# A change to a kernel

A Trainium2 kernel in raw Bass. Each change is traced through the code before it is run; then its result is given, and at the end why.

## The inputs

From the reference program:

~~~python
D_MODEL = 1024
BATCH = 1
SEQ = 256
DEPTH = 1
CHUNK = 64
CONV_DIM = D_MODEL
CONV_WIDTH = 31
GLA_HEADS = 4
GLA_DK = D_MODEL // 2
GLA_DV = D_MODEL
GLA_HK = GLA_DK // GLA_HEADS
GLA_HV = GLA_DV // GLA_HEADS
GATE_RANK = 16
GATE_TAU = 16.0
N_GROUPS = 8
EXPERTS_PER_GROUP = 8
N_EXPERTS = N_GROUPS * EXPERTS_PER_GROUP
TOP_K = 2
D_EXPERT = D_MODEL // 2
MOE_BLOCK = 128
LN_EPS = 1e-5
RMS_EPS = 1e-6
DEEPNORM_ALPHA = (2.0 * DEPTH) ** 0.25
DEEPNORM_BETA = (8.0 * DEPTH) ** -0.25
IN_SPLITS = (CONV_DIM, CONV_DIM, GLA_DK, GLA_DK, GLA_DV, GLA_DV, GATE_RANK, D_MODEL, D_MODEL)
D_IN_PROJ = sum(IN_SPLITS)
N_BRANCH = 4
BRANCH_W = D_MODEL // N_BRANCH
NEG_BIG = -1e30
LOG_FLOOR = 1e-30
HG_HEADS = 4
HG_DK = 128
HG_DV = BRANCH_W // HG_HEADS
POOL_WINDOWS = (2, 4, 8, 16)
POOL_GROUP = BRANCH_W // len(POOL_WINDOWS)
SA_HEADS = 4
SA_DH = BRANCH_W // SA_HEADS
IDX_HEADS = 8
IDX_DH = 64
TOPK_MAX = 256
Q_BLOCK = 128
N_MEM = 256
MEM_HEADS = 4
N_IN = sum(SPLIT_SIZES)
def setup_inputs(seed=0):
    out = dict(first_inputs(seed))
    for name, value in second_inputs(seed + 1).items():
        if name != "x":
            out[name + "_2"] = value
    return out
def setup_inputs(seed=0):
    import zlib
    import numpy as np
    out = dict(_drawn_inputs(seed))
    spreads = {}
    factors = {'b_in': 2.784,
     'conv_b': 3.034,
     'conv_ln_b': 4.501,
     'b_conv_out': 3.788,
     'b_gate_up': 2.757,
     'gla_norm_g': 2.8,
     'b_router_group': 5.668,
     'b_router_expert': 5.751,
     'norm_mem_2': 4.41}
    for name, (base, spread) in spreads.items():
        noise = np.random.default_rng([zlib.crc32(name.encode()), seed]).standard_normal(out[name].shape)
        drawn = base * np.exp(spread * noise) if base else spread * noise
        out[name] = __import__('jax').numpy.asarray(drawn.astype(out[name].dtype))
    for name, factor in factors.items():
        out[name] = (out[name] * factor).astype(out[name].dtype)
    return out
~~~

## The kernel

This version passes the check below. Parts that the changes do not touch are left out, as marked.

~~~python
from contextlib import ExitStack
import numpy as np
import concourse.bass as bass
from concourse import mybir
F32 = mybir.dt.float32
F32R = mybir.dt.float32r
I32 = mybir.dt.int32
ALU = mybir.AluOpType
ACT = mybir.ActivationFunctionType
AX = mybir.AxisListType.X
P = 128
T = 256
TT = T // P
D = 1024
DT = D // P
CHUNK = 64
NC = T // CHUNK
# ... lines 18 to 20 left out
GDK, GDV, RANK = 512, 1024, 16
NG, EPG, NE = 8, 8, 64
# ... lines 23 to 28 left out
HH, HDV = 4, 64
# ... lines 30 to 32 left out
FT = FF // P
# ... lines 34 to 38 left out
SHARED_COLS = 8 * 2048 + (RING - RING2) * SLOT_COLS
# ... lines 40 to 52 left out
CONST_SIZES = dict(ident=P, after=P, before=P, ones=P, j1024=P, j256=P, j64=P, chunk_of=2,
# ... lines 54 to 57 left out
    at, out = 0, {}
# ... lines 59 to 66 left out
CON, NCON = columns(CONST_SIZES)
# ... lines 68 to 72 left out
    put = lambda n, v: c.__setitem__((slice(None), slice(CON[n][0], sum(CON[n]))), v)
# ... lines 74 to 100 left out
    def __init__(self, sem, name):
        self.full = [sem(f"{name}_full{b}") for b in range(8)]
        self.free = [sem(f"{name}_free{b}") for b in range(8)]
        self.uses, self.place, self.turn = [0] * 8, {}, 0
    def take(self, pe, group):
        b = self.turn % 8
        self.turn += 1
        if self.uses[b]:
            pe.wait_ge(self.free[b], self.uses[b])
        self.uses[b] += 1
        self.place[group] = (b, self.uses[b])
        return b
    def wait_full(self, eng, group):
        b, n = self.place[group]
        eng.wait_ge(self.full[b], n)
        return b
    def wait_read(self, eng, group):
        b, n = self.place[group]
        eng.wait_ge(self.free[b], n)
# ... lines 120 to 122 left out
    def __init__(self, sem, name, slabs, places):
        self.slabs, self.places, self.last_group = slabs, dict(zip(slabs, places)), {}
        self.landed = {s: sem(f"{name}_landed{s}") for s in sorted(set(places))}
        self.count, self.before, last = {}, {}, {}
        for s, place in zip(slabs, places):
            self.before[s] = last.get(place)
            before = self.count[last[place]] if place in last else 0
            self.count[s] = before + 16 * (2 if s.startswith("br") else 0 if s == "a0" else 1)
            last[place] = s
    def wait_landed(self, pe, slab):
        pe.wait_ge(self.landed[self.slot(slab)], self.count[slab])
        return self.slot(slab)
    def slot(self, slab):
        return self.places[slab]
    def load(self, sp, banks, slab, dst, src):
        self.wait_free(sp, banks, slab)
        sp.dma_start(dst, src).then_inc(self.landed[self.slot(slab)], 16)
# ... lines 140 to 143 left out
    def __init__(self, eng):
        self.eng, self.count = eng, {}
    def done(self, ins, sem):
        ins.then_inc(sem, 1)
        self.count[sem.name] = self.count.get(sem.name, 0) + 1
        self.eng.wait_ge(sem, self.count[sem.name])
# ... lines 150 to 157 left out
IN_SLABS = ["g0", "a1", "g1", "k", "v0", "v1", "q", "r0", "r1", "ga0", "ga1", "gb0", "gb1"]
# ... lines 159 to 164 left out
class Chip:
    def __init__(self, nc, ctx, d):
        self.nc, self.ctx, self.d = nc, ctx, d
        self.names, self.lines = {}, {}
        sb = lambda name, cols, dt=F32: ctx.enter_context(nc.sbuf_tensor(name, [P, cols], dt))
        with nc.sbuf_tensor("shared", [P, SHARED_COLS], F32) as self.shared:
            pass
        self.parts_of = sb("parts", SHARED_COLS, F32R)
# ... lines 173 to 179 stand in the diff
        self.small = sb("small", GH * NC + GH)
        with nc.sbuf_tensor("rowbuf", [P, DT * T], F32) as self.rowbuf:
            pass
        self.rowbuf_parts = sb("rowbuf_parts", DT * T, F32R)
        self.stats = sb("stats", NSTAT)
        self.rounds_int = sb("rounds_int", 1, I32)
        self.psum = ctx.enter_context(nc.psum_tensor("psum", [P, 8, 512], F32))
        self.banks1 = self.banks2 = Banks(self.sem, "bank")
        self.ring1 = Ring(self.sem, "ring1", SLABS1, [(RING1_FIRST + i) % RING2 for i in range(len(SLABS1))])
        self.ring2 = Ring(self.sem, "ring2", SLABS2, PLACES2)
        self.ring2.before["ff1"] = "o0"
    def sem(self, name):
        if name not in self.names:
            self.names[name] = self.ctx.enter_context(self.nc.semaphore(name))
        return self.names[name]
    def line(self, name, eng):
        return self.lines.setdefault(name, Line(eng))
    def A(self, slot, cols=2048, at=0):
        if slot >= 4:
            a = (slot - 4) * 2048 + at
# ... lines 200 to 205 stand in the diff
        if at >= RING2 * SLOT_COLS:
            a = at - RING2 * SLOT_COLS + 8 * 2048
            return self.shared[:, a:a + cols]
        return self.ring[:, at:at + cols]
    def tiles(self, slot, n, w=T, at=0):
        return self.A(slot, n * w, at).rearrange("p (k t) -> p k t", k=n)
    def c(self, name):
        a, n = CON[name]
        return self.con[:, a:a + n]
# ... lines 215 to 217 left out
    def v(self, name, i=0, n=1):
        a = VEC[name][0] + i
        return self.vec[:, a:a + n]
    def row(self, name, at=0, n=None):
# ... lines 222 to 227 left out
        place = dict(b_out=(self.arena, 2 * 2048 + D), ln1_g=(self.arena, 3 * 2048), ln1_b=(self.arena, 3 * 2048 + D),
                     ln2_g=(self.rowbuf, 0), ln2_b=(self.rowbuf, D), n_mix_post=(self.arena, 3 * 2048),
                     n_ffn_pre=(self.arena, 3 * 2048 + D), n_ffn_post=(self.rowbuf, 0))
        buf, at = place[name]
# ... lines 232 to 238 left out
    def f_low(self, rows=RANK):
# ... lines 240 to 248 left out
    def slab(self, slot, k=DT):
        return self.ring_cols(slot * SLOT_COLS, SLOT_COLS).rearrange("p (k n) -> p k n", k=k)
def pe_group(K, pe, banks, group, weights, acts, out=(slice(0, P), slice(0, T)), bias=None):
    b = banks.take(pe, group)
    o = K.psum[out[0], b, out[1]]
    n = len(weights)
    for k in range(n):
        m = pe.matmul(o, weights[k], acts[k], start=(k == 0), stop=(k == n - 1 and bias is None))
    if bias is not None:
        m = pe.matmul(o, K.con[32:33, CON["ones"][0]:CON["ones"][0] + P], bias, start=False, stop=True)
    m.then_inc(banks.full[b], 1)
def ps_cols(K, b, n):
    return K.psum[:, b, 0:n]
def keep_clocked(K, pe, banks, group, n):
    b = banks.take(pe, group)
    for _ in range(n):
        m = pe.matmul(K.psum[:, b, 0:T], K.c("ident"), K.con[:, CON["after"][0]:CON["after"][0] + T], start=True, stop=True)
    m.then_inc(banks.full[b], 1)
    pe.drain().then_inc(banks.free[b], 1)
def pe_slab_tiles(K, pe, banks, ring, slab, groups, acts, first=0, last=True):
    w = K.slab(ring.wait_landed(pe, slab))
    for m, group in enumerate(groups):
        c = (first + m) * P
        pe_group(K, pe, banks, group, [w[:, k, c:c + P] for k in range(DT)], [acts[:, k, :] for k in range(DT)])
    if last:
        ring.last_group[slab] = groups[-1]
# ... lines 275 to 280 left out
def turn_rows(K, pe, banks, name, rows, t, halves=(0, 1)):
    for half in halves:
# ... lines 283 to 301 left out
        ins = line.eng.tensor_tensor(x[:, m, :], x[:, m, :], K.psum[:, b, 0:T], ALU.subtract)
# ... lines 303 to 307 left out
def three_passes(pe, out, w, x, start, stop):
    pe.matmul(out, w[0], x[0], start=start, stop=False)
    pe.matmul(out, w[0], x[1], start=False, stop=False)
    return pe.matmul(out, w[1], x[0], start=False, stop=stop)
def act_std(K, line, banks, group, out, eps):
    b = banks.wait_full(line.eng, group)
    line.read(line.eng.activation(out, K.psum[:, b, 0:T], ACT.Sqrt, bias=K.c(eps)), banks, group)
def dve_rstd(K, line, banks, group, out):
    banks.wait_read(line.eng, group)
    line.done(line.eng.reciprocal(out, out), K.sem("dve_steps"))
def wide(ap, n):
    p, w = ap.shape
    return ap.unsqueeze(1).to_broadcast([p, n, w])
def upad(K):
    return K.arena[:, 2048:2048 + DT * (T + PAD)].rearrange("p (k t) -> p k t", k=DT)
class InSplit:
    SLABS = ["g0", "a1", "g1", "k", "v0", "v1", "q", "r0", "r1", "ga0", "ga1"]
    ROWS = ("k", "v0", "v1")
    BUFS = 3
    def __init__(self, K):
        self.K = K
        self.x = [K.parts(s).rearrange("p (k t) -> p k t", k=DT) for s in (11, 15)]
        self.units = 4 * len(self.SLABS)
    def unit(self, slab):
        return 4 * self.SLABS.index(slab)
    def part(self, n, low):
        k = 2 if self.SLABS[n // 4] in self.ROWS else DT
        return self.K.parts(12 + n % self.BUFS, 1024, 1024 * low).rearrange("p (k n) -> p k n", k=k)
    def source(self, eng, n):
        slab, i = self.SLABS[n // 4], n % 4
        w = self.K.slab(self.K.ring1.wait_landed(eng, slab))
        return w[:, 2 * i:2 * i + 2, :] if slab in self.ROWS else w[:, :, i * P:(i + 1) * P]
    def wait_read(self, eng, n):
        slab, i = self.SLABS[n // 4], n % 4
        if slab not in self.ROWS:
            name = slab[:-1] if slab[-1] in "01" else slab
            self.K.banks1.wait_full(eng, f"{name}{i + (4 if slab[-1] == '1' else 0)}")
        elif i == 3:
            self.K.banks1.wait_full(eng, f"{slab}_{TT - 1}")
        else:
            eng.wait_ge(self.K.sem("rows_read"), 3 * self.ROWS.index(slab) + i + 1)
    def high(self, L, n):
        src = self.source(L.eng, n)
        if n >= self.BUFS:
            self.wait_read(L.eng, n - self.BUFS)
        L.done(L.eng.activation(self.part(n, 0), src, ACT.Copy), self.K.sem("in_high"))
    def low(self, L, n):
        src = self.source(L.eng, n)
        L.eng.wait_ge(self.K.sem("in_high"), n + 1)
        L.done(L.eng.tensor_tensor(self.part(n, 1), src, self.part(n, 0).bitcast(F32), ALU.subtract),
# ... lines 358 to 363 stand in the diff
    tiles = lambda name, a, n: [f"{name}{m}" for m in range(a, a + n)]
    q = K.tiles(5, GH)
# ... lines 366 to 381 left out
    def slab_tiles(slab, name, a, some=range(4)):
# ... lines 383 to 391 left out
    for slab, name, a in (("g0", "g", 0), ("a1", "a", 4), ("g1", "g", 4)):
# ... lines 393 to 466 left out
    for pair in range(2):
# ... lines 468 to 473 left out
        m.then_inc(B.full[b], 1)
    slab_tiles("ga1", "ga", 4)
    pe.drain().then_inc(S("moe_read0"), FREED)
# ... lines 477 to 483 left out
    pe_group(K, pe, B, "conv_mean", [K.c("j1024")] * DT, [conv[:, j, :] for j in range(DT)])
    pe_slab_tiles(K, pe, B, R, "go1", tiles("go", 4, 2), y, last=False)
# ... lines 486 to 518 stand in the diff
    def logits(t, half):
        group = f"logits{t}"
        b = B.place[group][0] if half else B.take(pe, group)
        B.wait_read(pe, f"turn_x{t}_{half}")
        for k in range(4 * half, 4 * half + 4):
            m = pe.matmul(ps_cols(K, b, NG + NE), V.x[:, k, t * P:(t + 1) * P], V.w_router[:, k, :], start=(k == 0),
# ... lines 525 to 544 stand in the diff
    sg = K.tiles(4, DT)
    def evac(group, out, func, bias=0.0, scale=1.0, rows=slice(0, P), cols=slice(0, T)):
        b = B.wait_full(act, group)
        L.read(act.activation(out, ps[rows, b, cols], func, bias=bias, scale=scale), B, group)
# ... lines 549 to 556 left out
    def softplus():
# ... lines 558 to 560 left out
        flat = K.A(10, TT * GDK)
        L.done(act.activation(flat, K.A(10, TT * GDK, TT * GDK), ACT.Abs), S("soft_steps"))
        L.done(act.activation(flat, flat, ACT.Exp, scale=-1.0), S("soft_steps"))
        L.done(act.activation(flat, flat, ACT.Ln, bias=1.0), S("soft"))
    def outputs(slab, i):
        if slab in ("g0", "g1"):
# ... lines 567 to 582 left out
        elif slab in ("v0", "v1"):
# ... lines 584 to 589 left out
        elif slab in ("r0", "r1"):
            m = i + 4 * int(slab[1])
            evac(f"r{m}", K.tiles(7, DT)[:, m, :], ACT.Silu, bias=K.v("b_r", m))
        elif slab in ("ga0", "ga1"):
# ... lines 594 to 600 left out
    for n in range(split.units + split.BUFS):
        if n < split.units:
            split.high(L, n)
        done = n - split.BUFS
        if done < 0:
            continue
        slab, i = InSplit.SLABS[done // 4], done % 4
# ... lines 608 to 610 left out
        elif slab in ("r0", "r1") and i % 2:
# ... lines 612 to 615 left out
        elif slab == "ga0" and i == 1:
            b = B.wait_full(act, "o_ms")
            L.read(act.activation(K.stat("o_rstd", 0, TT * GH), ps[:, b, 0:TT * GH], ACT.Sqrt, bias=K.c("rms_eps")),
# ... lines 619 to 626 stand in the diff
    act_std(K, L, B, "conv_var", K.rstd(0), "ln_eps")
    act.preload_act_table(ACT.Silu)
    act.wait_ge(S("conv_normed"), 1)
# ... lines 630 to 636 stand in the diff
        L.done(act.activation(K.stat("sd", t), K.stat("mean_var", 2 * t + 1), ACT.Sqrt, bias=K.c("ln_eps")), S("row_sd"))
    def turned_rows(t, half):
        g = f"turn_x{t}_{half}"
# ... lines 640 to 650 stand in the diff
    ps = K.psum
    u = upad(K)
    L.done(dve.memset(K.f_low(RANK + 1), 1.0), S("ones_row"))
# ... lines 654 to 656 left out
    for m in range(DT):
        dve.wait_ge(S("x_high"), m + 1)
# ... lines 659 to 662 left out
    taps, tap, after, turn = S("taps"), [0] * DT, [0] * DT, [0]
# ... lines 664 to 729 left out
        done = n - split.BUFS
# ... lines 731 to 742 left out
        elif n in (30, 32, 34, 36):
            next_state((n - 30) // 2)
        elif n in (39, 40):
# ... lines 746 to 759 left out
    ga, gb, m8 = K.tiles(8, DT), K.tiles(9, DT), K.tiles(2, DT)
    def gate_gla(m):
        b = B.wait_full(dve, f"go{m}")
        B.wait_read(dve, f"gb{m}")
        L.read(dve.tensor_tensor(gb[:, m, :], ps[:, b, 0:T], gb[:, m, :], ALU.mult), B, f"go{m}")
    def gate_conv(m):
        b = B.wait_full(dve, f"co{m}")
        B.wait_read(dve, f"ga{m}")
# ... lines 768 to 775 stand in the diff
    for m in (4, 5):
# ... lines 777 to 804 stand in the diff
            for t in range(TT):
                L.done(dve.scalar_tensor_tensor(x1[:, t, :], x1[:, t, :], ALPHA1, K.gain("b_out"), ALU.mult, ALU.add),
# ... lines 807 to 812 stand in the diff
        b = B.wait_full(dve, g)
        L.read(dve.tensor_tensor(x1[:, t, cols], ps[:, b, :], x1[:, t, cols], ALU.add), B, g)
        L.done(dve.bn_stats(K.stat("bn", 12 * t + 6 * s, 6), x1[:, t, cols]), S("dve_steps"))
    def gathered(t):
        L.done(dve.bn_aggr(K.stat("mean_var", 2 * t, 2), K.stat("bn", 12 * t, 12)), S("ln1_stats"))
# ... lines 818 to 820 left out
        L.done(dve.tensor_scalar(K.stat("part", t), K.stat("mean_var", 2 * t), K.stat("rstd", t), -1.0, ALU.mult, ALU.mult),
               S("dve_steps"))
        L.done(dve.scalar_tensor_tensor(W.logits[:, t, :], W.router_const[:, 0:NG + NE], K.stat("part", t),
                                        W.router_const[:, NG + NE:], ALU.mult, ALU.add), S("dve_steps"))
    def centred(t):
        B.wait_full(dve, f"turn_x{t}_1")
        L.done(dve.scalar_tensor_tensor(x1[:, t, :], x1[:, t, :], K.stat("mean_var", 2 * t), K.gain("ln1_g"),
                                        ALU.subtract, ALU.mult), S("dve_steps"))
    def logits(t):
# ... lines 830 to 847 stand in the diff
def scaled_rows(K, L, t):
    x1 = K.tiles(1, TT, D)
    L.done(L.eng.scalar_tensor_tensor(x1[:, t, :], x1[:, t, :], K.stat("rstd", t), K.gain("ln1_b"), ALU.mult, ALU.add),
           K.sem("x1"))
def block1_sp(K, sp):
    S, R, d = K.sem, K.ring1, K.d
# ... lines 854 to 858 left out
        cols = slice(1024 * half, 1024 * half + 1024)
# ... lines 860 to 866 left out
    def load(slab):
        if slab in IN_SLABS:
            src = d["w_in"][IN_SLABS.index(slab)]
        else:
            w = dict(co="w_conv_out", go="w_gla_out", wo="w_out")[slab[:2]]
            src = d[w][int(slab[2])]
        before = R.before[slab]
        if before in InSplit.SLABS:
# ... lines 875 to 881 left out
    for slab in SLABS1[2:-4]:
        load(slab)
    sp.wait_ge(S("o_squares"), 1)
    sp.dma_start(moe_views(K).w_router, d["w_router"].rearrange("(k p) n -> p k n", p=P)).then_inc(S("router_in"), 16)
    sp.dma_start(K.A(5, NG + NE, 1610)[32:33, :], d["rows"][:, ROW["b_rt"][0]:NROW]).then_inc(S("router_in"), 16)
    sp.wait_ge(S("gla_conv"), GLA_CONV["gla_in"])
    K.banks1.wait_full(sp, "ga7")
    sp.dma_start(K.tiles(10, DT), d["mem"].rearrange("(k p) t -> p k t", p=P)).then_inc(S("second_in"), 16)
# ... lines 890 to 897 stand in the diff
    sp.dma_start(K.tiles(1, TT, D), d["x_rows"].rearrange("(t p) n -> p t n", p=P)).then_inc(S("x_rows_in"), 16)
    load("wo1")
    sp.wait_ge(S("conv_act"), DT)
    for name in ("ln1_g", "ln1_b"):
        K.load_gain(sp, name)
def load_params(K, eng):
    S, d = K.sem, K.d
    eng.dma_start(K.vec[:, :], d["vecs"]).then_inc(S("params_in"), 16)
    eng.dma_start(K.con[:, :], d["consts"]).then_inc(S("params_in"), 16)
    eng.dma_start(K.rowbuf[32:33, 0:NROW], d["rows"]).then_inc(S("params_in"), 16)
    eng.dma_start(K.w_gate_up(), d["w_gate_up"]).then_inc(S("params_in"), 16)
CUTS = 2
SLAB_COLS = 2 * SLOT_COLS
SLABS3 = [(name, cut) for name in ("w1", "w3", "w2") for cut in range(CUTS)]
RSLABS = 4
PAIR = 2
USES = PAIR * len(SLABS3) // RSLABS
FREED = 2
PLACES = (4, 2, 6, 0)
MOE_BANK = dict(pick=(6, 7), turn_sel=3, up=(4, 5), turn_h=0, down=(1, 2), put=(6, 7, 4, 5))
def moe_views(K):
    class V:
        x = K.tiles(0, DT)
        x_rows = K.tiles(1, TT, D)
        total = K.tiles(2, TT, D)
# ... lines 923 to 929 left out
        w_router = K.tiles(5, DT, NG + NE)
        place = K.tiles(5, TT, NE, 576)
        weight = K.tiles(5, TT, NE, 704)
        chosen = K.tiles(5, TT, NE, 832)
    return V
class MoeRing:
    EXTRA = {1: 0}
    def __init__(self, K):
        self.K = K
    def turn(self, i, first=False):
        return i - (sum(e < i for e in self.EXTRA) if first else len(self.EXTRA))
    def slab(self, t, k):
        place = PLACES[t % RSLABS]
        if place >= RING:
            cols = self.K.A(6 + 2 * (place - RING), SLAB_COLS)
        else:
            cols = self.K.ring_cols(place * SLOT_COLS, SLAB_COLS)
        return cols.rearrange("p (e k n) -> p e k n", e=QUAD, k=k)
    def quarters(self):
        K = self.K
# ... lines 950 to 960 left out
    def wait_landed(self, eng, n, t):
        eng.wait_ge(self.landed(t), n * (16 * USES) + 16 * (t // RSLABS + 1))
    def wait_passed(self, eng, n, i):
        t = self.turn(i)
        eng.wait_ge(self.passed(t), n * USES + t // RSLABS + FREED + 1)
# ... lines 966 to 972 stand in the diff
             out=(slice(0, P), slice(0, NE)))
    pe_group(K, pe, B, "chose", [K.c("ones"), K.c("ones")], [V.chosen[:, 0, :], V.chosen[:, 1, :]],
# ... lines 975 to 978 left out
    def quad(pair, half, first=False):
        n = pair * PAIR + half
        pe.wait_ge(S("sel_built"), n * 4 + 2)
        if first and half == 0:
            pe.wait_ge(S("x1"), TT)
        else:
            pe.wait_ge(S("total_added"), n * 4)
        def pick(a, b):
# ... lines 987 to 996 left out
        for name, bank in zip(("w1", "w3"), MOE_BANK["up"]):
# ... lines 998 to 1021 left out
        bank = MOE_BANK["turn_sel"]
# ... lines 1023 to 1063 left out
    for half in range(PAIR):
# ... lines 1065 to 1068 left out
        for half in range(PAIR):
            quad(pair, half)
    pe.drain().then_inc(S("moe_over"), 1)
def moe_act(K, act):
    S, ps, B, L = K.sem, K.psum, K.banks1, K.line("act", act)
    V = moe_views(K)
    W = router_views(K)
    act.wait_ge(S("group_below"), 1)
    for t in range(TT):
        L.done(act.activation(W.gexp[:, t, :], W.logits[:, t, 0:NG], ACT.Exp, bias=W.group_max[:, t:t + 1],
                              accum_out=W.gsum[:, t:t + 1]), S("group_exp"))
# ... lines 1080 to 1085 stand in the diff
    L.done(act.activation(W.over, W.over, ACT.Copy, accum_out=W.count), S("rounds_counted"))
    ring, bound = MoeRing(K), act.alloc_register("act_rounds")
    last_of = lambda half, name: ring.index(half, name, CUTS - 1)
    def quad(pair, half):
        n = pair * PAIR + half
        act.wait_ge(S("picked"), n * 2 + 2)
        act.activation(K.A(3, 512, 512), ps[:, MOE_BANK["pick"][1], :], ACT.Copy).then_inc(S("picked_act"), 1)
# ... lines 1093 to 1129 left out
def router_views(K):
    class W:
        logits = K.tiles(5, TT, NG + NE, 960)
        group8 = K.tiles(5, TT, 8, 1104)
        group_max = K.A(5, TT, 1120)
        gexp = K.tiles(5, TT, NG, 1122)
        gsum = K.A(5, TT, 1138)
# ... lines 1137 to 1139 left out
        top8 = K.tiles(5, TT, 8, 1300)
        expert8 = K.tiles(5, TT, 8, 1316)
        expert_max = K.A(5, TT, 1332)
        work = K.tiles(5, TT, NE, 1334)
        eexp = K.tiles(5, TT, NE, 1462)
        sums = K.A(5, TT, 1590)
# ... lines 1146 to 1151 stand in the diff
    return W
def last(ap, n):
    p, a = ap.shape
    return ap.unsqueeze(2).to_broadcast([p, a, n])
def moe_dve(K, dve):
    S, ps, B, L = K.sem, K.psum, K.banks1, K.line("dve", dve)
    V, W = moe_views(K), router_views(K)
    step = S("dve_steps")
    tt = lambda out, a, b, op: L.done(dve.tensor_tensor(out, a, b, op), step)
    ts = lambda out, a, s1, s2, op0, op1=None: L.done(
        dve.tensor_scalar(out, a, s1, s2, op0, op1) if op1 is not None else dve.tensor_scalar(out, a, s1, None, op0), step)
    peak = lambda out, a, op=ALU.max: L.done(dve.tensor_reduce(out, a, AX, op), step)
# ... lines 1164 to 1176 left out
    L.done(dve.tensor_copy(W.expert8[:, :, 0:2], W.top8[:, :, 0:2]), step)
    for t in range(TT):
        L.done(dve.match_replace(W.work[:, t, :], W.expert8[:, t, :], W.masked[:, t, :], NO_VALUE), step)
# ... lines 1180 to 1192 stand in the diff
               B, f"before{t}")
    b = B.wait_full(dve, "chose")
    L.read(dve.tensor_reduce(W.most, ps[:, b, 0:NE], AX, ALU.max), B, "chose")
# ... lines 1196 to 1198 left out
    def quad(pair, r, q, half):
        n = pair * PAIR + half
        first = q * (PAIR * QUAD) + half * QUAD
        if half == 0:
            dve.wait_ge(S("round_moved"), r + 1)
        for t in range(TT):
# ... lines 1205 to 1210 stand in the diff
        dve.wait_ge(S("picked"), n * 2 + 1)
        dve.tensor_copy(K.A(3, 512), ps[:, MOE_BANK["pick"][0], :]).then_inc(S("picked_dve"), 1)
# ... lines 1213 to 1217 left out
        dve.tensor_tensor(V.hidden, V.hidden, ps[:, MOE_BANK["up"][1], :], ALU.mult).then_inc(S("gated"), 1)
        dve.wait_ge(S("down0"), n + 1)
        dve.tensor_copy(K.A(4, 512, 1024), ps[:, MOE_BANK["down"][0], :]).then_inc(S("y_dve"), 1)
        dve.wait_ge(S("total_ready"), 1)
        for j, bank in enumerate(MOE_BANK["put"]):
            dve.wait_ge(S("put"), n * 4 + j + 1)
            part = V.total[:, j % TT, 512 * (j // TT):512 * (j // TT) + 512]
# ... lines 1225 to 1233 left out
    for half in range(2):
# ... lines 1235 to 1239 left out
    def inverse(t, of, sem):
        dve.wait_ge(S("row_sd"), ROW_SD[of] + t + 1)
        L.done(dve.reciprocal(K.stat("rstd", t), K.stat("sd", t)), sem)
    def scaled(t):
# ... lines 1244 to 1252 left out
    scaled(1)
    inverse(1, "pre", step)
# ... lines 1255 to 1266 stand in the diff
    i %= PAIR * len(SLABS3)
    name, cut = SLABS3[i % len(SLABS3)]
    sp.wait_ge(ring.passed(t), pair * USES + t // RSLABS + FREED)
    sp.sem_inc(S("set_wanted"), 1)
    dst = ring.slab(t, 1).rearrange("p e k n -> p k (e n)")
    src = d[name].rearrange("s p n -> p s n")[:, bass.ds(first + (i // len(SLABS3) * CUTS + cut), 1), :]
    if not final:
        sp.dma_start(dst, src).then_inc(ring.landed(t), 16)
# ... lines 1275 to 1278 left out
    for piece in range(4):
        h = slice(SLAB_COLS // 4 * piece, SLAB_COLS // 4 * piece + SLAB_COLS // 4)
        sp.dma_start(dst[:, :, h], src[:, :, h]).then_inc(S(f"w2_piece{piece}") if piece else ring.landed(t), 16)
def moe_load_extra(K, sp, n):
    name, cut = SLABS3[1]
    sp.dma_start(MoeRing(K).quarters()[n], K.d[name][cut, :, 2048 * n:2048 * n + 2048]).then_inc(K.sem("extra_landed"), 16)
def moe_sp(K, sp):
    S, ring = K.sem, MoeRing(K)
    load = lambda *args, **kinds: moe_load(K, sp, *args, **kinds)
    ahead = RSLABS + len(ring.EXTRA)
# ... lines 1289 to 1296 stand in the diff
    sp.wait_ge(S("rounds_known"), 1)
    rounds = sp.value_load(K.rounds_int[0:1, 0:1], min_val=1, max_val=ROUNDS)
    pairs = NQ // PAIR
    whole = PAIR * len(SLABS3)
# ... lines 1301 to 1312 left out
    half = 32 >> n
# ... lines 1314 to 1317 left out
        half = lambda s, h: K.tiles(s, HH, T, 1024 * h)
# ... lines 1319 to 1334 left out
        self.least, self.sums = self.stat(8, 2 * AH), self.stat(24, 2 * AH)
# ... lines 1336 to 1338 left out
        self.mem = K.tiles(10, DT)
# ... lines 1340 to 1346 left out
    UNITS = ([("z1", i, f"hf{i}") for i in range(4)] + [("z2", 2 + i, f"hg{i}") for i in range(2)]
             + [("z2", i, "hi1") for i in range(2)] + [("z3", i, g) for i, g in enumerate(("pz0", "pz1", "sq0", "sq1"))]
             + [("z4", i, g) for i, g in ((1, "iq0"), (2, "iq1"), (3, "iq2"), (0, "sk"))]
             + [("z5", i, g) for i, g in enumerate(("iq3", "ik", "mq0", "mq1"))]
             + [(f"gate{g}_{half}", i, f"gate{g}_{2 * half + i // 2}") for g, half in
                ((1, 0), (1, 1), (3, 0), (3, 1), (0, 0), (0, 1), (2, 0), (2, 1)) for i in range(4)]
             + [("o0", i, None) for i in range(4)])
    DEPTH = 4
    def __init__(self, K):
        self.K = K
        whole = lambda a: a.rearrange("p (k t) -> p k t", k=DT)
        self.u = whole(K.parts(13)), whole(K.rowbuf_parts[:, :])
        self.highs = K.ring_parts[HIGHS][:, :].rearrange("p (k n) -> p k n", k=DT)
    def of(self, slab):
        return [n for n, u in enumerate(self.UNITS) if u[0] == slab]
    def part(self, n, low):
        slab, i, _ = self.UNITS[n]
        if not low:
            return self.highs[:, :, n % self.DEPTH * P:(n % self.DEPTH + 1) * P]
        return self.K.ring_parts[self.K.ring2.slot(slab)][:, :].rearrange("p (k n) -> p k n", k=DT)[:, :, i * P:(i + 1) * P]
    def high(self, L, n):
        slab, i, _ = self.UNITS[n]
        src = self.K.slab(self.K.ring2.wait_landed(L.eng, slab))[:, :, i * P:(i + 1) * P]
        if n >= self.DEPTH:
            self.K.banks2.wait_full(L.eng, self.UNITS[n - self.DEPTH][2])
        L.done(L.eng.activation(self.part(n, 0), src, ACT.Copy), self.K.sem("mid_high"))
    def low(self, L, n):
        slab, i, _ = self.UNITS[n]
        src = self.K.slab(self.K.ring2.slot(slab))[:, :, i * P:(i + 1) * P]
        L.eng.wait_ge(self.K.sem("mid_high"), n + 1)
        L.done(L.eng.tensor_tensor(self.part(n, 1), src, self.part(n, 0).bitcast(F32), ALU.subtract),
               self.K.sem("mid_low"))
UNITS_UP, UNITS = 2 * FT, 3 * FT
PART_BUFS = 4
CROSS_BUFS = 2
class Split:
    def __init__(self, K):
        self.K = K
        whole = lambda s, n, at=0: K.parts(s, n * T, at).rearrange("p (k t) -> p k t", k=n)
# ... lines 1386 to 1388 left out
        self.both = K.parts(4, 2 * DT * T).rearrange("p (a k t) -> p k a t", a=2, k=DT)
# ... lines 1390 to 1392 left out
    def part(self, n, low):
        return self.K.parts(12 + n % PART_BUFS, 1024, 1024 * low)
    def source(self, eng, n):
        K, R = self.K, self.K.ring2
# ... lines 1397 to 1403 left out
    def high(self, L, n):
        K, B, before = self.K, self.K.banks2, n - PART_BUFS
        src = self.source(L.eng, n)
        if before >= UNITS_UP:
            L.eng.wait_ge(K.sem("down_read"), before - UNITS_UP + 1)
        elif before >= 0:
            B.wait_full(L.eng, f"ff{before}")
        L.done(L.eng.activation(self.shaped(n, 0), src, ACT.Copy), K.sem("unit_high"))
    def low(self, L, n):
        K = self.K
        src = self.source(L.eng, n)
        L.eng.wait_ge(K.sem("unit_high"), n + 1)
        L.done(L.eng.tensor_tensor(self.shaped(n, 1), src, self.shaped(n, 0).bitcast(F32), ALU.subtract),
               K.sem("unit_low"))
def second_pe(K, pe):
    B, R, S, ps = K.banks2, K.ring2, K.sem, K.psum
    V = Views2(K)
# ... lines 1421 to 1448 left out
    def split_tiles(slab, some=range(4)):
# ... lines 1450 to 1463 left out
        R.last_group[slab] = group
# ... lines 1465 to 1509 left out
        R.last_group[slab] = f"br{i}_{PAIRS - 1}"
# ... lines 1511 to 1648 left out
    sp = Split(K)
# ... lines 1650 to 1661 left out
    down = {(t, half): B.take(pe, f"dn{t}_{half}") for t in range(TT) for half in range(2)}
# ... lines 1663 to 1911 left out
    def lows(a, b):
        for n in range(a, b):
            mid.low(L, n)
# ... lines 1915 to 2203 left out
    def load(slab, src, k=DT):
        view = K.slab(R.slot(slab), k)
        R.load(sp, B, slab, view[:, 0:src.shape[1], 0:src.shape[2]], src)
# ... lines 2207 to 2363 left out
~~~

## The check

Each version is built for the chip and then run in the instruction-level simulator with its race detector on. The run must end, and the outputs must be finite and agree with the reference within bounds. A version can fail by a data race, a semaphore race, a deadlock, NaN or inf, wrong values, a read of memory that it has not written, or a refusal by the build. The simulator fills memory that was never written with NaN and refuses most reads of bytes that still belong to an earlier tile. The race detector takes semaphore waits and drains, with what follows from them, as order. Queue order serves between TensorE's matmuls and transposes, except in the row-tile case below; on another engine it does not order a compute instruction's write after an earlier compute instruction's read, whatever the distance. It also counts as data races, when nothing orders them, two engines on one PSUM bank and 32-partition quadrant, reads included; two matmuls from different row tiles of one tiling mode into one bank and quadrant; and two Pool instructions in which different Q7 cores both read or both write the same 16 partitions, the cores being counted from each operand's start partition. A wait on an engine's compute instruction covers its earlier compute instructions. Most reads of SBUF or PSUM bytes last written under another tensor's name are refused, padding included.

## Change 1, to the kernel above

~~~diff
--- before.py
+++ after.py
@@ -173,7 +173,9 @@
         with nc.sbuf_tensor("ring", [P, RING2 * SLOT_COLS], F32) as self.ring:
             pass
         self.ring_parts = [sb(f"ring_parts{i}", SLOT_COLS, F32R) for i in range(RING2)]
-        self.arena = sb("arena", 4 * 2048)
+        with nc.sbuf_tensor("arena", [P, 4 * 2048], F32) as self.arena:
+            pass
+        self.arena_parts = sb("arena_parts", 4 * 2048, F32R)
         self.con = sb("con", NCON)
         self.vec = sb("vec", NVEC)
         self.wf = sb("wf", DT * RANK)
@@ -200,6 +202,8 @@
             return self.shared[:, a:a + cols]
         return self.arena[:, slot * 2048 + at:slot * 2048 + at + cols]
     def parts(self, slot, cols=2048, at=0):
+        if slot < 4:
+            return self.arena_parts[:, slot * 2048 + at:slot * 2048 + at + cols]
         a = (slot - 4) * 2048 + at
         return self.parts_of[:, a:a + cols]
     def ring_cols(self, at, cols):
@@ -358,6 +362,44 @@
                self.K.sem("in_low"))
     def wait_low(self, eng, n):
         eng.wait_ge(self.K.sem("in_low"), n + 1)
+class EndSplit:
+    UNITS, CONV = 16, 8
+    READ, FIRST = 3 * len(InSplit.ROWS), 4 * len(InSplit.SLABS)
+    def __init__(self, K):
+        self.K = K
+        whole = lambda slot: K.parts(slot).rearrange("p (k t) -> p k t", k=DT)
+        self.cu, self.m8 = (whole(11), whole(4)), (whole(0), whole(2))
+    def slab(self, n):
+        return ("co0", "co1", "wo0", "wo1")[n // 4]
+    def cut(self, ap, n):
+        i = n % 4
+        return ap[:, :, i * P:(i + 1) * P] if n < self.CONV else ap[:, 2 * i:2 * i + 2, :]
+    def part(self, n, low):
+        K, i = self.K, n % 4
+        if low:
+            return self.cut(K.ring_parts[K.ring1.slot(self.slab(n))][:, :].rearrange("p (k n) -> p k n", k=DT), n)
+        if i < 2:
+            flat = K.rowbuf_parts[:, 1024 * i:1024 * i + 1024]
+        else:
+            flat = K.parts(7 if n < self.CONV else 11, 1024, 1024 * (i - 2))
+        return flat.rearrange("p (k n) -> p k n", k=DT if n < self.CONV else 2)
+    def high(self, L, n):
+        K, B = self.K, self.K.banks1
+        src = self.cut(K.slab(K.ring1.wait_landed(L.eng, self.slab(n))), n)
+        if n in (2, 3):
+            B.wait_full(L.eng, "go7")
+        elif n in (10, 11):
+            B.wait_full(L.eng, "co7")
+        elif 4 <= n < 10:
+            B.wait_full(L.eng, f"co{n - 4}")
+        elif n >= 12:
+            L.eng.wait_ge(K.sem("rows_read"), self.READ + n - 11)
+        L.done(L.eng.activation(self.part(n, 0), src, ACT.Copy), K.sem("in_high"))
+    def low(self, L, n):
+        K = self.K
+        src = self.cut(K.slab(K.ring1.slot(self.slab(n))), n)
+        L.eng.wait_ge(K.sem("in_high"), self.FIRST + n + 1)
+        L.done(L.eng.tensor_tensor(self.part(n, 1), src, self.part(n, 0).bitcast(F32), ALU.subtract), K.sem("in_low"))
 def block1_pe(K, pe):
     B, R, S = K.banks1, K.ring1, K.sem
     x = K.tiles(0, DT)
@@ -486,33 +528,35 @@
     pe.wait_ge(S("conv_squares"), 1)
     pe_group(K, pe, B, "conv_var", [K.c("j1024")] * DT, [squares[:, j, :] for j in range(DT)])
     pe_slab_tiles(K, pe, B, R, "go1", tiles("go", 6, 2), y, first=2)
-    pe.wait_ge(S("mem_squares"), 1)
-    pe_group(K, pe, B, "mem_ms", [K.c("j1024")] * DT, [K.tiles(6, DT)[:, j, :] for j in range(DT)])
-    pe.wait_ge(S("conv_act"), DT)
-    cu = K.tiles(4, DT)
-    for s in range(2):
-        pe_slab_tiles(K, pe, B, R, f"co{s}", tiles("co", 4 * s, 4), cu)
+    end = EndSplit(K)
+    for n in range(EndSplit.CONV):
+        b = B.take(pe, f"co{n}")
+        pe.wait_ge(S("in_low"), end.FIRST + n + 1)
+        w = end.part(n, 0), end.part(n, 1)
+        for j in range(DT):
+            if n == 0:
+                pe.wait_ge(S("x_low"), DT + j + 1)
+            ins = three_passes(pe, K.psum[:, b, 0:T], [p[:, j, :] for p in w], [p[:, j, :] for p in end.cu], j == 0,
+                               j == DT - 1)
+        ins.then_inc(B.full[b], 1)
     for i in (1, 2):
         pe.drain().then_inc(S(f"moe_read{i}"), FREED)
-    W = router_views(K)
-    ones_row = K.con[32:33, CON["ones"][0]:CON["ones"][0] + P]
-    pe.wait_ge(S("router_sums"), 2)
-    b = B.take(pe, "router_const")
-    pe.matmul(ps_cols(K, b, 2 * (NG + NE)), K.c("ones"), W.column_sums, start=True, stop=False)
-    pe.matmul(K.psum[:, b, NG + NE:2 * (NG + NE)], ones_row, K.A(5, NG + NE, 1610)[32:33, :], start=False, stop=True)\
-      .then_inc(B.full[b], 1)
-    m8, V, rows = K.tiles(2, DT), moe_views(K), K.tiles(1, TT, D)
-    def project(t, s, k0=0, k1=DT):
-        w = K.slab(R.wait_landed(pe, f"wo{s}"))
+    W, V, rows = router_views(K), moe_views(K), K.tiles(1, TT, D)
+    def project(t, s, i):
+        n = EndSplit.CONV + 4 * s + i
         group = f"wo{t}_{s}"
-        b = B.take(pe, group) if k0 == 0 else B.place[group][0]
-        for j in range(k0, k1):
+        b = B.take(pe, group) if i == 0 else B.place[group][0]
+        pe.wait_ge(S("in_low"), end.FIRST + n + 1)
+        w = end.part(n, 0), end.part(n, 1)
+        for j in range(2):
+            k = 2 * i + j
             if s == t == 0:
-                pe.wait_ge(S("merged1"), j + 1)
-            ins = pe.matmul(K.psum[:, b, :], m8[:, j, t * P:(t + 1) * P], w[:, j, :], start=(j == 0), stop=(j == DT - 1))
-        if k1 == DT:
+                pe.wait_ge(S("x_low"), 2 * DT + k + 1)
+            ins = three_passes(pe, K.psum[:, b, :], [p[:, k, t * P:(t + 1) * P] for p in end.m8], [p[:, j, :] for p in w],
+                               k == 0, k == DT - 1)
+        if i == 3:
             ins.then_inc(B.full[b], 1)
-        R.last_group[f"wo{s}"] = group
+        return ins
     def turn(t, half):
         B.wait_read(pe, f"wo{t}_{half}")
         turn_rows(K, pe, B, "turn_x", rows, t, (half,))
@@ -525,20 +569,38 @@
                           stop=(k == DT - 1))
         if half:
             m.then_inc(B.full[b], 1)
-    project(0, 0)
-    project(0, 1)
-    turn(0, 0)
-    project(1, 0)
-    turn(0, 1)
-    project(1, 1, 0, 4)
+    for i in range(4):
+        project(0, 0, i)
+        ins = project(1, 0, i)
+        if i < 3:
+            ins.then_inc(S("rows_read"), 1)
+        else:
+            pe.drain().then_inc(S("rows_read"), 1)
+    R.last_group["wo0"], R.last_group["wo1"] = "wo1_0", "wo1_1"
+    for i in range(4):
+        project(0, 1, i)
+    pe.wait_ge(S("router_sums"), 3)
+    b = B.take(pe, "router_const")
+    pe.matmul(ps_cols(K, b, 2 * (NG + NE)), K.c("ones"), W.column_sums, start=True, stop=True).then_inc(B.full[b], 1)
+    for i in range(2):
+        project(1, 1, i)
+    for half in range(2):
+        turn(0, half)
+    for i in (2, 3):
+        project(1, 1, i)
+    pe.drain().then_inc(S("moe_read3"), FREED)
     turn(1, 0)
     logits(0, 0)
     logits(0, 1)
-    project(1, 1, 4, DT)
-    pe.drain().then_inc(S("moe_read3"), FREED)
+    turn(1, 1)
     logits(1, 0)
-    turn(1, 1)
     logits(1, 1)
+    b = B.take(pe, "mem_ms")
+    for k in range(DT):
+        if k % 4 == 0:
+            pe.wait_ge(S("mem_squares"), k // 4 + 1)
+        m = pe.matmul(K.psum[:, b, 0:T], K.c("j1024"), K.tiles(2, DT)[:, k, :], start=(k == 0), stop=(k == DT - 1))
+    m.then_inc(B.full[b], 1)
 def block1_act(K, act):
     B, S, L = K.banks1, K.sem, K.line("act", act)
     ps = K.psum
@@ -619,8 +681,9 @@
                    B, "o_ms")
     for m in range(DT):
         evac(f"gb{m}", K.tiles(9, DT)[:, m, :], ACT.Sigmoid, bias=K.v("b_gb", m))
-    act.wait_ge(S("second_in"), 16)
-    L.done(act.activation(K.A(6), K.A(10), ACT.Square), S("mem_squares"))
+    end = EndSplit(K)
+    for n in (0, 1):
+        end.high(L, n)
     act.preload_act_table(ACT.Sqrt)
     act.wait_ge(S("gla_conv"), GLA_CONV["conv_centred"])
     L.done(act.activation(K.A(1), K.A(3), ACT.Square), S("conv_squares"))
@@ -630,7 +693,16 @@
     for m in range(DT):
         L.done(act.activation(K.tiles(4, DT)[:, m, :], K.tiles(3, DT)[:, m, :], ACT.Silu,
                               bias=K.v("cln_b", m), scale=K.v("cln_g", m)), S("conv_act"))
-    act_std(K, L, B, "mem_ms", K.A(5, T, 1756), "rms_eps")
+    act.preload_act_table(ACT.Sqrt)
+    for n in (2, 3):
+        end.high(L, n)
+    for m in range(DT):
+        if m + 4 < 10:
+            end.high(L, m + 4)
+        act.wait_ge(S("merged1"), m + 1)
+        L.done(act.activation(end.m8[0][:, m, :], K.tiles(2, DT)[:, m, :], ACT.Copy), S("x_high"))
+    for n in range(10, EndSplit.UNITS):
+        end.high(L, n)
     x1 = K.tiles(0, DT)
     def row_sd(t):
         act.wait_ge(S("ln1_stats"), t + 1)
@@ -640,11 +712,19 @@
         B.wait_full(act, g)
         L.read(act.activation(x1[:, 4 * half:4 * half + 4, t * P:(t + 1) * P], turned(K, B, "turn_x", t, half), ACT.Copy),
                B, g)
+    def mem_squares(half):
+        cols = slice(1024 * half, 1024 * half + 1024)
+        L.done(act.activation(K.A(2)[:, cols], K.A(10)[:, cols], ACT.Square), S("mem_squares"))
     row_sd(0)
-    for t in range(TT):
-        for half in range(2):
-            turned_rows(t, half)
+    for half in range(2):
+        turned_rows(0, half)
+    act.wait_ge(S("second_in"), 16)
+    act.wait_ge(S("moe_read3"), FREED)
+    turned_rows(1, 0)
+    mem_squares(0)
+    turned_rows(1, 1)
     row_sd(1)
+    mem_squares(1)
     act.preload_act_table(ACT.Exp)
 def block1_dve(K, dve):
     B, S, L = K.banks1, K.sem, K.line("dve", dve)
@@ -768,8 +848,25 @@
         L.read(dve.scalar_tensor_tensor(ga[:, m, :], ps[:, b, 0:T], K.v("b_co", m), ga[:, m, :], ALU.add, ALU.mult),
                B, f"co{m}")
         L.done(dve.tensor_tensor(m8[:, m, :], ga[:, m, :], gb[:, m, :], ALU.add), S("merged1"))
+    x1, W, V, end = K.tiles(1, TT, D), router_views(K), moe_views(K), EndSplit(K)
+    cu = K.tiles(4, DT)
+    def lows(a, b):
+        for n in range(a, b):
+            end.low(L, n)
+    def act_parts(m):
+        dve.wait_ge(S("conv_act"), m + 1)
+        L.done(dve.tensor_copy(end.cu[0][:, m, :], cu[:, m, :]), S("dve_steps"))
+        L.done(dve.tensor_tensor(end.cu[1][:, m, :], cu[:, m, :], end.cu[0][:, m, :].bitcast(F32), ALU.subtract), S("x_low"))
+    def merged_low(m):
+        dve.wait_ge(S("x_high"), DT + m + 1)
+        L.done(dve.tensor_tensor(end.m8[1][:, m, :], m8[:, m, :], end.m8[0][:, m, :].bitcast(F32), ALU.subtract), S("x_low"))
+    def router_sums(name, scaled, out):
+        gain = last(K.v(name, 0, DT), NG + NE)
+        L.done(dve.tensor_tensor(scaled, V.w_router, gain, ALU.mult), S("dve_steps"))
+        L.done(dve.tensor_reduce(out, scaled.rearrange("p k n -> p n k"), AX, ALU.add), S("router_sums"))
     for m in range(4):
         gate_gla(m)
+    lows(0, 2)
     b = B.wait_full(dve, "conv_mean")
     L.read(dve.tensor_tensor(conv, conv, wide(ps[:, b, 0:T], DT), ALU.subtract), B, "conv_mean")
     dve.sem_inc(S("gla_conv"), 1)
@@ -777,28 +874,17 @@
         gate_gla(m)
     dve_rstd(K, L, B, "conv_var", K.rstd(0))
     L.done(dve.tensor_tensor(conv, conv, wide(K.rstd(0), DT), ALU.mult), S("conv_normed"))
-    for m in (6, 7):
-        gate_gla(m)
-    x1, W = K.tiles(1, TT, D), router_views(K)
-    mem, mem_rstd = K.tiles(10, DT), K.A(5, T, 1756)
-    V = moe_views(K)
-    def router_sums(name, scaled, out):
-        gain = last(K.v(name, 0, DT), NG + NE)
-        L.done(dve.tensor_tensor(scaled, V.w_router, gain, ALU.mult), S("dve_steps"))
-        L.done(dve.tensor_reduce(out, scaled.rearrange("p k n -> p n k"), AX, ALU.add), S("router_sums"))
+    gate_gla(6)
+    for m in range(DT):
+        act_parts(m)
+    gate_gla(7)
+    lows(2, 4)
     for m in range(DT):
         gate_conv(m)
-        if m == 1:
-            dve.wait_ge(S("router_in"), 32)
-            router_sums("ln1_shift", W.scaled, W.column_sums[:, NG + NE:])
-        elif m == 2:
-            router_sums("ln1_gain", V.w_router, W.column_sums[:, 0:NG + NE])
-        if m == 0:
-            dve_rstd(K, L, B, "mem_ms", mem_rstd)
-        else:
-            for j in (m - 1,) if m < DT - 1 else (m - 1, m):
-                L.done(dve.scalar_tensor_tensor(mem[:, j, :], mem[:, j, :], K.v("n_mem", j), mem_rstd, ALU.mult,
-                                                ALU.mult), S("mem_normed"))
+        if m + 4 < 10:
+            lows(m + 4, m + 5)
+        if m:
+            merged_low(m - 1)
         if m == 3:
             dve.wait_ge(S("x_rows_in"), 16)
             K.wait_gain(dve, "ln1_b")
@@ -807,6 +893,15 @@
                        S("dve_steps"))
             for a in (W.group8, W.expert8):
                 L.done(dve.memset(a, NO_VALUE), S("dve_steps"))
+    merged_low(DT - 1)
+    lows(10, 13)
+    dve.wait_ge(S("router_in"), 32)
+    router_sums("ln1_shift", W.scaled, W.column_sums[:, NG + NE:])
+    b_rt = W.column_sums[32:33, NG + NE:]
+    L.done(dve.tensor_tensor(b_rt, b_rt, K.A(5, NG + NE, 1610)[32:33, :], ALU.add), S("router_sums"))
+    lows(13, 14)
+    router_sums("ln1_gain", V.w_router, W.column_sums[:, 0:NG + NE])
+    lows(14, 15)
     def add_out(t, s):
         cols = slice(512 * s, 512 * s + 512)
         g = f"wo{t}_{s}"
@@ -830,18 +925,19 @@
         b = B.wait_full(dve, f"logits{t}")
         L.read(dve.scalar_tensor_tensor(W.logits[:, t, :], ps[:, b, 0:NG + NE], K.stat("rstd", t), W.logits[:, t, :],
                                         ALU.mult, ALU.add), B, f"logits{t}")
+    add_out(0, 0)
+    lows(15, 16)
+    add_out(1, 0)
+    add_out(0, 1)
+    gathered(0)
     b = B.wait_full(dve, "router_const")
     L.read(dve.tensor_copy(W.router_const, ps[:, b, 0:2 * (NG + NE)]), B, "router_const")
-    add_out(0, 0)
-    add_out(0, 1)
-    gathered(0)
     logit_shift(0)
-    add_out(1, 0)
     centred(0)
     scaled_rows(K, L, 0)
-    logits(0)
     add_out(1, 1)
     gathered(1)
+    logits(0)
     centred(1)
     logit_shift(1)
     logits(1)
@@ -890,8 +986,6 @@
     K.load_gain(sp, "b_out")
     load("co0")
     moe_load(K, sp, 0, 0, 0, True)
-    for n in (0, 1):
-        moe_load_extra(K, sp, n)
     for slab in ("co1", "wo0"):
         load(slab)
     K.banks1.wait_full(sp, "conv_var")
@@ -966,7 +1060,6 @@
 def moe_pe(K, pe):
     S, ps, B = K.sem, K.psum, K.banks1
     V = moe_views(K)
-    keep_clocked(K, pe, B, "clocked1", 9)
     pe.wait_ge(S("chosen"), 1)
     pe_group(K, pe, B, "before0", [K.c("before")], [V.chosen[:, 0, :]], out=(slice(0, P), slice(0, NE)))
     pe_group(K, pe, B, "before1", [K.c("ones"), K.c("before")], [V.chosen[:, 0, :], V.chosen[:, 1, :]],
@@ -1080,6 +1173,11 @@
     act.wait_ge(S("expert_below"), 1)
     for t in range(TT):
         L.done(act.activation(W.eexp[:, t, :], W.masked[:, t, :], ACT.Exp, bias=W.expert_max[:, t:t + 1]), S("expert_exp"))
+    for t in range(TT):
+        L.done(act.activation(W.top2_exp[:, t, :], W.top8[:, t, 0:2], ACT.Exp, bias=W.expert_max[:, t:t + 1],
+                              accum_out=W.sums[:, t:t + 1]), S("expert_exp"))
+    act.preload_act_table(ACT.Sqrt)
+    act_std(K, L, B, "mem_ms", K.A(5, T, 1756), "rms_eps")
     act.wait_ge(S("x1"), TT)
     L.done(act.activation(K.A(2), K.A(1), ACT.Copy, scale=ALPHA1), S("total_ready"))
     act.wait_ge(S("over"), 1)
@@ -1146,6 +1244,7 @@
         most = K.A(5, 1, 1592)
         over = K.A(5, ROUNDS, 1594)
         count = K.A(5, 1, 1602)
+        top2_exp = K.tiles(5, TT, 2, 1604)
         scaled = K.tiles(5, DT, NG + NE, 576)
         column_sums = K.A(5, 2 * (NG + NE), 1152)
         router_const = K.A(5, 2 * (NG + NE), 1334)
@@ -1180,13 +1279,6 @@
     ts(V.chosen, W.work, 0.5 * NO_VALUE, None, ALU.is_gt)
     dve.sem_inc(S("chosen"), 1)
     scaled_rows(K, L, 1)
-    dve.wait_ge(S("expert_exp"), TT)
-    tt(W.eexp, W.eexp, V.chosen, ALU.mult)
-    peak(W.sums, W.eexp, ALU.add)
-    dve.wait_ge(S("group_exp"), TT)
-    tt(W.sums, W.sums, W.gsum, ALU.mult)
-    L.done(dve.reciprocal(W.sums, W.sums), step)
-    tt(V.weight, W.eexp, last(W.sums, NE), ALU.mult)
     for t in range(TT):
         b = B.wait_full(dve, f"before{t}")
         L.read(dve.scalar_tensor_tensor(V.place[:, t, :], ps[:, b, 0:NE], 1.0, V.chosen[:, t, :], ALU.add, ALU.mult),
@@ -1205,6 +1297,7 @@
             dve.tensor_tensor(by_slot(V.sel[:, t, :]), wide(K.c("slot_iota"), QUAD),
                               last(V.place[:, t, bass.ds(first, QUAD)], SLOTS), ALU.is_equal).then_inc(S("sel_built"), 1)
         dve.wait_ge(S("sel_built"), n * 4 + 2)
+        dve.wait_ge(S("weighted"), 1)
         for t in range(TT):
             dve.tensor_tensor(by_slot(V.wsel[:, t, :]), by_slot(V.sel[:, t, :]),
                               last(V.weight[:, t, bass.ds(first, QUAD)], SLOTS), ALU.mult).then_inc(S("sel_built"), 1)
@@ -1255,12 +1348,31 @@
     L.done(dve.tensor_scalar(u_rows[:, 1, :], x2[:, 1, :], K.stat("rstd", 1), None, ALU.mult), S("u_rows1"))
 def moe_pool(K, pool):
     S, B, W, L = K.sem, K.banks1, router_views(K), K.line("pool", pool)
-    step = S("pool_steps")
+    step, V = S("pool_steps"), moe_views(K)
+    pool.wait_ge(S("group_exp"), TT)
+    pool.wait_ge(S("expert_exp"), 2 * TT)
+    L.done(pool.tensor_tensor(W.sums, W.sums, W.gsum, ALU.mult), step)
+    L.done(pool.tensor_scalar(W.group_max, K.c("ones")[:, 0:TT], -1.0, None, ALU.mult), step)
+    def inverse(out, a, error):
+        L.done(pool.tensor_tensor(out, a, W.group_max[:, 0:1].to_broadcast(list(a.shape)), ALU.pow), step)
+        L.done(pool.tensor_tensor(error, a, out, ALU.mult), step)
+        L.done(pool.tensor_scalar(error, error, -1.0, 2.0, ALU.mult, ALU.add), step)
+        L.done(pool.tensor_tensor(out, out, error, ALU.mult), step)
+    inverse(W.gsum, W.sums, W.top2_exp[:, :, 0])
+    pool.wait_ge(S("chosen"), 1)
+    L.done(pool.tensor_tensor(W.eexp, W.eexp, V.chosen, ALU.mult), step)
+    L.done(pool.tensor_tensor(V.weight, W.eexp, last(W.gsum, NE), ALU.mult), S("weighted"))
     B.wait_read(pool, "chose")
     L.done(pool.tensor_scalar(W.over, K.c("rounds"), W.most, None, ALU.is_lt), S("over"))
     pool.wait_ge(S("rounds_counted"), 1)
     L.done(pool.tensor_copy(K.rounds_int[:, :], W.count), step)
     pool.sem_inc(S("rounds_known"), 1)
+    mem = K.tiles(10, DT)
+    B.wait_read(pool, "mem_ms")
+    inverse(K.A(5, T), K.A(5, T, 1756), K.A(5, T, 256))
+    L.done(pool.tensor_tensor(mem, mem, wide(K.A(5, T), DT), ALU.mult), step)
+    for j in range(DT):
+        L.done(pool.tensor_scalar(mem[:, j, :], mem[:, j, :], K.v("n_mem", j), None, ALU.mult), S("mem_normed"))
 def moe_load(K, sp, i, first, pair, start=False, final=False):
     S, d, ring = K.sem, K.d, MoeRing(K)
     t = ring.turn(i, start)
@@ -1289,8 +1401,11 @@
     load(2, 0, 0, True)
     moe_load_extra(K, sp, 2)
     sp.wait_ge(S("merged1"), DT)
-    for i in (3, 4):
-        load(i, 0, 0, True)
+    load(3, 0, 0, True)
+    sp.wait_ge(S("moe_read3"), FREED)
+    for n in (0, 1):
+        moe_load_extra(K, sp, n)
+    load(4, 0, 0, True)
     for t in range(TT):
         K.banks1.wait_full(sp, f"logits{t}")
     moe_load_extra(K, sp, 3)
~~~

### Trace

1. Hunks in diff order.
 - `arena` gets an F32R twin `arena_parts`; `parts()` serves slots below 4.
 - `EndSplit`: 16 units in rowbuf, slots 7, 11, 4, 0, 2 and the ring slots; `in_high`, `in_low`, `rows_read`.
 - PE: co and wo in three passes, router_const without its bias matmul, reordered turns, `mem_ms` last.
 - ACT: highs, merged highs, mem squares in slot 2.
 - DVE: lows, `act_parts`, `merged_low`, router sums after the gate loop, new add_out order.
 - SP: extra quarters 0 and 1 after `moe_read3`.
 - MoE: `keep_clocked` removed, top-2 exponentials at slot 5 column 1604, mem sqrt on ACT, weights and mem normalisation on Pool, `weighted`.

2. Aliases. `arena` is released and `arena_parts` of the same size is allocated at once, as `ring` and `shared` do it. Names: PE reads slots 0 and 2 as `arena_parts`, written by ACT (`end.m8[0]`) and DVE (`end.m8[1]`). DVE reads `m8` under `arena`, then overwrites the same bytes. Slot 4 goes from `shared` to `parts_of` per m, after `conv_act` m+1. Later slot 0 and 2 reads under `arena` follow fresh writes by `turned_rows` and `mem_squares`. The names hold.

3. Counts. FIRST = 4*11 = 44, READ = 9. Unit 0 is low when `in_low` reaches 45, which PE awaits; unit 15 gives 60. `x_low` is 8 from the x parts; `act_parts` raises it to 16 (PE awaits 9..16) and `merged_low` to 24 (PE awaits 17..24). `x_high` 8+m+1 is likewise ACT's merged copy. `rows_read` gains four: three on matmuls that carry no other increment and one on a drain because the last matmul carries `full`. high(12) awaits 10, high(15) awaits 13. These agree.

4. Are high buffers reused early? rowbuf column block 0 serves n = 0, 4, 8, 12: high(4) waits co0, high(8) waits co4, high(12) waits `rows_read` 10, i.e. project(1,0,0), the last reader of unit 8. Slot 7 serves 2, 3, 6, 7: first go7, then co2, co3. Slot 11 holds `cu[0]` until co7, then n = 10, 11, 14, 15. Low parts overwrite their own slab cut in the ring after `in_high`; other cuts stay under `ring`. Closed.

5. Does the ACT/DVE/PE chain cycle? DVE runs lows(0,2) before the conv mean; ACT highs 0 and 1 come before its wait on `conv_centred`, so they need only co0 landed. lows(2,4) need go7, whose PE issue precedes co0. Middle trip m=4: gate_conv(4) needs co4; lows(8,9) needs high(8), needs co4; merged_low(3) needs ACT's copy of m=3, which follows `merged1` 4. End: lows(10,13) includes unit 12, which needs project(1,0,0), which needs low 8 and `x_low` 18; merged_low(7) precedes. Low 15 stands after add_out(0,0), which needs project(0,0,3), i.e. units 8..11 only. project(0,1,3) needs low 15, and PE does not hold DVE there. No cycle. Banks also: co6 and co7 come eight takes after go6 and go7, which DVE has read before.

6. Slot 0 and 2 reuse. `turned_rows(0,·)` writes t=0 columns of slot 0 while project(1,1,2..3) still reads t=1 columns; every t=0 projection precedes the turn on PE, and a matmul's completion covers earlier ones, since the Trainium skill's tensor engine page has matmuls complete in order. `turned_rows(1,·)` and `mem_squares` wait `moe_read3` at 2, the drain after project(1,1,3). The b_out gain lies at slot 2 columns 1024..2047; at m==3 only m8 columns 0..1023 are written, so it is intact when read. Closed.

7. Does the moved router work clobber anything? `scaled` covers 576..1151; `group8` covers 1104..1119. The memset to `NO_VALUE` at m==3 now comes before `router_sums("ln1_shift", W.scaled, ...)`, which overwrites it with products. `expert8` at 1316 is spared. The consumer of `group8` is in lines left out. If it is used like `expert8`, with the leading entry copied in and the rest filler for a match, then finite products would need to equal a group logit exactly to matter; the old filler was a value meant to match nothing of use. The printed lines show no failure, but the point stays open.

8. router_const. b_rt is added on partition 32 to columns 72..143 of the column sums; the ones matmul sums over partitions, so it enters once, as the removed matmul did. `router_sums` reaches 3 after shift, b_rt and gain, and PE awaits 3. This also orders the in-place gain on `w_router` before the logits.

9. Turns and logits. turn(0,h) needs add_out(0,h) read; DVE does (0,0), low 15, (1,0), (0,1), gathered(0), router_const, whose PE issue precedes. centred(0) waits turn_x0_1; add_out(1,1) follows project(1,1,3). turn(1,1) waits add_out(1,1), which does not need logits(0). mem_ms then waits squares 1 and 2; ACT's second follows row_sd(1), which needs gathered(1). It terminates.

10. SP. Quarters 0 and 1 now wait `moe_read3`; their places are in lines left out, but that drain covers PE's last reads of rowbuf and slot 11. load(3) still waits `merged1` and its ring place; with `moe_read2` after co, slot 7 is free of unit reads. co slabs no longer set `last_group`; no printed later ring1 load follows them.

11. MoE weights. ACT's top-2 exponentials accumulate the two terms that `chosen` marks, so `sums` matches the removed reduction. `top2_exp` is 1604..1607, between `count` 1602 and b_rt 1610. Pool waits group_exp 2 and expert_exp 4 before writing `group_max`, `gsum`, `sums`; ACT's reads are covered, and DVE's earlier reads through expert_below. The inverse is a**-1 with one Newton step, a being positive. All Pool operands are SBUF and every step waits its own semaphore, so the Q7 cores are ordered. DVE reads `V.weight` after `weighted`. Is pow accepted there? The Trainium skill does not say.

12. Mem. ACT reads `mem_ms` after the expert exponentials; Pool waits that read, then writes slot 5 columns 0..511. PE's last `w_router` read precedes `mem_ms` on PE, so those bytes are free of it. ACT writes `total` in slot 2 after it waited `mem_ms` full. Whether `sel` or a fixed MoE bank touches these places, with the take count one lower without `keep_clocked`, rests on lines left out.

13. Weighing. No printed line yields a certain fault. The order of memset and `scaled` over `group8` is the nearest to wrong values but looks inert; the late `mem_ms` bank read beside fixed banks is a possible race on unseen lines. The riskiest new access, ACT's overwriting of slot 0 while wo still reads, is closed by disjoint columns and `act.wait_ge(S("moe_read3"), FREED)`. The forecast is a pass, with moderate confidence.

Verdict before the run: it passes the check (chance of passing: 63 in 100).

### Result

The version failed with a data race.

~~~text
PsumBankConflict: PSUM bank conflict (core 0): PE WRITE(psum) and the earlier Activation READ(psum) both use PSUM bank 4, partitions 0-31, and nothing orders them: the earlier instruction is Activation instruction #158 and engine PE is only synchronized with Activation instructions through #157.
Prior Instruction I-6003 : ACT Activation wait:S[bank_full4]>=13 out=[dt.float32@shared_set+3804:[[24576, 128], [1, 256]]] in=[dt.float32@psum_set+2048:[[4096, 128], [1, 256]], dt.float32@con_set+931:[[940, 128], [1, 1]], 1, 0] func=ActivationFunctionType.Sqrt  update:S[bank_free4]++1
Current Instruction I-1817 :  PE Matmult wait:S[moe_landed0]>=16 out=[dt.float32@psum_set+2048:[[4096, 32], [1, 512]]] in=[dt.float32@shared_set+16384:[[24576, 128], [1, 512]], dt.float32@arena_set+6144:[[8192, 128], [1, 32]]] start_tensor_calc=True stop_tensor_calc=False tile_size=(128, 32) tile_position=(0, 0) 
~~~

## Trying a fix

Steps 12 and 13 name this race. ACT #158 is the `mem_ms` Sqrt reading bank 4; PE, ordered only through #157, writes it as `MOE_BANK["up"]`, waiting for `moe_landed0` alone. The first quad must await the `bank_free4` increment, which `x1` and `sel_built` do not imply.

~~~diff
--- before.py
+++ after.py
@@ -1074,4 +1074,5 @@
         pe.wait_ge(S("sel_built"), n * 4 + 2)
         if first and half == 0:
+            B.wait_read(pe, "mem_ms")
             pe.wait_ge(S("x1"), TT)
         else:
~~~

The new wait precedes every pick and up matmul of the first quad, so ACT's bank 4 read is ordered before them. ACT reaches that Sqrt after the expert exponentials, and these need nothing from a quad, so no cycle arises. Banks 5 to 7 hold `before0`, `before1` and `chose`, which DVE reads before `sel_built`. The remaining risk is a hidden fault in slot 5, the Pool work or the second block's bank turns, on left-out lines. Chance of passing: 77 in 100.

The patched version passed the check.

The run confirms that `B.wait_read(pe, "mem_ms")` removes the reported race and that nothing hidden behind it fails the check; it was not run on a chip. That the first quad is called with `first` true was a guess at left-out lines, which the pass supports. "Steps 12 and 13 name this race" overstates: step 13 calls it "a possible race on unseen lines". The patch cures the fault, but it also makes the first picks, on banks 6 and 7, wait for the `Sqrt`, which only the bank 4 write needs.

## Why change 1 failed

The deciding rule is the check's: two engines on one PSUM bank and 32-partition quadrant race unless semaphore waits or drains order them, reads included. The PSUM page of the Trainium skill says a TensorE write against a ScalarE read there raises `PSUM_COLLISION` and can return wrong data, so a chip is exposed when they overlap. Before the change, `mem_ms` was taken and read before the output projections.

The trace in hindsight. Step 12 went wrong. It stopped at "Whether `sel` or a fixed MoE bank touches these places" and deferred the point, although `MOE_BANK` is printed. It also noted the lost `keep_clocked` take without counting banks. From there `turn_x1_1`, `logits1`, `mem_ms`, `before0`, `before1`, `chose` are consecutive takes, and the message's bank 4 puts `chose` at 7, so no take up to it revisits 4, while `up` writes it. Pool's `B.wait_read(pool, "mem_ms")` comes after `weighted`, so it orders nothing for PE here.

In the kernel before the change the corresponding late bank was that of `turn_x1_1`, and `B.wait_read(pe, f"turn_x{t}_{half}")` in `logits` made PE wait for ACT's read.

Step 13 called this bank read a possible race, then set it aside. The `group8` doubt of step 7 also stands in the patched version, whose patch does not touch it, so it does not fail this check.

To carry over. When a PSUM group is moved to just before code that uses fixed banks without the allocator, or a take is removed there, count the bank it lands in and name the wait by which the first fixed-bank write follows its read.
